# A change to a kernel

A Trainium2 kernel in Tile. Each change is traced through the code before it is run; then its result is given, and at the end why.

## The inputs

From the reference program:

~~~python
D_MODEL = 2048
BATCH = 1
SEQ = 256
DEPTH = 1
HEAD_DIM = 128
N_MIX_HEADS = D_MODEL // HEAD_DIM
A_HEADS = N_MIX_HEADS // 4
B_HEADS = (N_MIX_HEADS - A_HEADS) // 2
C_HEADS = N_MIX_HEADS - A_HEADS - B_HEADS
A_DK = HEAD_DIM
A_DV = HEAD_DIM
A_W = A_HEADS * A_DK
B_W = B_HEADS * HEAD_DIM
C_W = C_HEADS * HEAD_DIM
MIX_W = A_W + B_W + C_W
IN_SPLITS = [A_W, A_W, A_W, A_W, B_W, B_W, B_W, B_HEADS, C_W, C_W, C_W]
IN_COLS = sum(IN_SPLITS)
A_CHUNK = 64
B_Q_BLOCK = 128
C_BLOCK = 256
C_TOPK = 3
C_Q_BLOCK = 64
D_FF = 5632
CONV_W = 3
PLE_DIM = 256
EPS = 1e-6
TINY = 1e-30
NEG = -1e30
MIX_WIDTH = D_MODEL
ATTN_HEAD_DIM = 64
ATTN_WIDTH = MIX_WIDTH // 2
ATTN_HEADS = ATTN_WIDTH // ATTN_HEAD_DIM
DILATION_PATTERNS = ((128, 1), (512, 4), (2048, 16))
QBLK = 128
GLA_WIDTH = MIX_WIDTH - ATTN_WIDTH
GLA_HEADS = 4
GLA_KEY_WIDTH = GLA_WIDTH // 2
GLA_HEAD_DK = GLA_KEY_WIDTH // GLA_HEADS
GLA_HEAD_DV = GLA_WIDTH // GLA_HEADS
GLA_GATE_RANK = 16
GLA_GATE_TAU = 16.0
def setup_inputs(seed=0):
    out = dict(first_inputs(seed))
    for name, value in second_inputs(seed + 1).items():
        if name != "x":
            out[name + "_2"] = value
    return out
def setup_inputs(seed=0):
    import zlib
    import numpy as np
    out = dict(_drawn_inputs(seed))
    spreads = {}
    factors = {'attn_norm': 3.324,
     'fox_bf': 3.708,
     'hgrn_onorm': 7.82,
     'fox_qnorm': 8.0,
     'fox_knorm': 8.0,
     'moba_qnorm': 8.0,
     'moba_knorm': 8.0,
     'ffn_norm': 3.572,
     'conv_b': 8.0,
     'ple_norm': 200.0,
     'attn_norm_w_2': 4.369,
     'rel_bias_table_2': 13.458,
     'gla_gate_b_fwd_2': 6.519,
     'gla_gate_b_bwd_2': 6.834,
     'gla_norm_w_2': 22.958,
     'ffn_norm_w_2': 15.415,
     'final_norm_w_2': 22.344}
    for name, (base, spread) in spreads.items():
        noise = np.random.default_rng([zlib.crc32(name.encode()), seed]).standard_normal(out[name].shape)
        drawn = base * np.exp(spread * noise) if base else spread * noise
        out[name] = __import__('jax').numpy.asarray(drawn.astype(out[name].dtype))
    for name, factor in factors.items():
        out[name] = (out[name] * factor).astype(out[name].dtype)
    return out
~~~

## The kernel

This version passes the check below. Parts that the changes do not touch are left out, as marked.

~~~python
import math
from contextlib import ExitStack
from itertools import count
import numpy as np
import concourse.bass as bass
import concourse.tile as tile
from concourse import mybir
from concourse._compat import with_exitstack
F32 = mybir.dt.float32
F32R = mybir.dt.float32r
AF = mybir.ActivationFunctionType
ALU = mybir.AluOpType
AX = mybir.AxisListType
P = 128
T = 256
D = 2048
KT = D // P
NCH = D // 512
FF = 5632
KG = 2
EPS = 1e-6
TINY = 1e-30
NEG = -1e30
W_IN_SIZES = dict(aq=512, af=512, ai=512, ag=512, bq=768, bk=768, bv=768, bf=6, cq=768, ck=768, cv=768)
W_IN_ORDER = ["af", "aq", "ai", "ag", "bf", "bq", "bk", "bv", "cq", "ck", "cv"]
W_IN_WIDTHS = [512, 512, 512, 512, 262, 512, 512, 512, 512, 512, 512, 512, 512, 256]
# ... lines 27 to 29 left out
W_D = [512] * 4
W_FF = [512] * 11
class Weight:
    def __init__(self, ap, kt, widths):
        self.ap, self.kt, self.widths = ap, kt, widths
        self.base = [0]
        for n in widths:
            self.base.append(self.base[-1] + kt * P * n)
    def block(self, c, g):
        n = self.widths[c]
        sz = P * KG * n
        o = self.base[c] + g * sz
        return self.ap[o : o + sz].rearrange("(p f) -> p f", p=P)
@with_exitstack
def two_blocks_kernel(ctx: ExitStack, tc: tile.TileContext, A: dict, out: bass.AP):
    nc = tc.nc
    sb = ctx.enter_context(tc.tile_pool(name="sb", bufs=1))
    ps = ctx.enter_context(tc.tile_pool(name="ps", bufs=4, space=bass.MemoryType.PSUM))
    dr = ctx.enter_context(tc.tile_pool(name="dr", bufs=1, space=bass.MemoryType.DRAM))
    uid = count()
    def new(shape, tag, bufs, dt=F32):
        return sb.tile(shape, dt, tag=tag, bufs=bufs, name=f"{tag}_{next(uid)}")
    def t4k(dt=F32):
        return new([P, 1024], "t4k", 4, dt)
    def t2k():
        return new([P, 512], "t2k", 8)
    def t1k():
        return new([P, T], "t1k", 6)
    def col(n):
        return new([P, n], f"col{n}", 8)
    def chunk_tile(dt=F32):
        return new([P, 2, 512], "pj", 8, dt)
    def psum(tag="tp"):
        return ps.tile([P, 512], F32, tag=tag, bufs=4, name=f"{tag}_{next(uid)}")
    act, dve, pe, pool = nc.scalar.activation, nc.vector, nc.tensor, nc.gpsimd
    W = {
        "in": Weight(A["w_in"], 16, W_IN_WIDTHS),
        "out": Weight(A["w_out"], 16, W_D),
        "gate": Weight(A["w_gate"], 16, W_FF),
        "up": Weight(A["w_up"], 16, W_FF),
        "down": Weight(A["w_down"], 44, W_D),
        "pgate": Weight(A["w_ple_gate"], 16, W_D),
        "pproj": Weight(A["w_ple_proj"], 2, W_D),
        "in2": Weight(A["w_in_2"], 16, W_IN2_WIDTHS),
        "out2": Weight(A["w_out_2"], 16, W_D),
        "gate2": Weight(A["w_gate_2"], 16, W_FF),
        "up2": Weight(A["w_up_2"], 16, W_FF),
        "down2": Weight(A["w_down_2"], 44, W_D),
    }
    loads, ahead = count(), [False]
    def load_weight(w, c, g):
        deep = ahead[0] and next(loads) % 7 > 2
        raw = new([P, KG * 512], "t4k", 4) if deep else new([P, KG * 512], "raw", 3)
        nc.sync.dma_start(raw[:, : KG * w.widths[c]], w.block(c, g))
        return raw
    ident = new([P, P], "ident", 1)
# ... lines 86 to 98 left out
    CONV = [cols[:, 64 + 44 * i : 108 + 44 * i] for i in range(3)]
    CONVB = cols[:, 196:240]
    FQN, FKN, MQN, MKN = (cols[:, 240 + i : 241 + i] for i in range(4))
    mhalf = new([P, 16], "mhalf", 1)
    dve.memset(mhalf, -0.5)
    def split_weight(w, c, g, tiles=None):
        n = KG * w.widths[c]
        raw = early.pop(0) if early else load_weight(w, c, g)
        hi, lo = tiles or (new([P, KG * 512], "whi", 5, F32R), new([P, KG * 512], "wlo", 5, F32R))
        with tc.high_priority():
            act(hi[:, :n], raw[:, :n], AF.Copy)
            dve.tensor_tensor(lo[:, :n], raw[:, :n], hi[:, :n].bitcast(F32), op=ALU.subtract)
        return hi, lo
    side, tick = [], [0]
    def add_side(gen, after=0):
        side.append([tick[0] + after, gen])
    def pump(width=2):
        tick[0] += 1
        for entry in [e for e in side if e[0] <= tick[0]][:width]:
            wait = next(entry[1], None)
            if wait is None:
                side.remove(entry)
            else:
                entry[0] = tick[0] + wait
    def three_products(o, xhi, xlo, m, wh, wl, first, last):
        tok = slice(m * P, (m + 1) * P)
        pe.matmul(o, xhi[:, tok], wh, start=first, stop=False)
        pe.matmul(o, xhi[:, tok], wl, start=False, stop=False)
        pe.matmul(o, xlo[:, tok], wh, start=False, stop=last)
    def product(w, c, xs, k0=0, order=None, width=2):
        n = w.widths[c]
        acc = [psum("acc"), psum("acc")]
        groups = order if order is not None else list(range(len(xs) // KG))
        for gi, g in enumerate(groups):
            while any(x is None for x in xs[g * KG : g * KG + KG]):
                pump()
            hi, lo = split_weight(w, c, k0 // KG + g)
            for j in range(KG):
                xhi, xlo = xs[g * KG + j]
                first = gi == 0 and j == 0
                last = gi == len(groups) - 1 and j == KG - 1
                wh, wl = hi[:, j * n : (j + 1) * n], lo[:, j * n : (j + 1) * n]
                for m in range(2):
                    three_products(acc[m][:, :n], xhi, xlo, m, wh, wl, first, last)
            pump(width)
        return acc
    def stationary(src, tag, scale=None):
        hi = new([P, T], tag, 32, F32R)
        lo = new([P, T], tag, 32, F32R)
        if scale is None:
            act(hi, src, AF.Copy)
            dve.tensor_tensor(lo, src, hi.bitcast(F32), op=ALU.subtract)
        else:
            act(hi, src, AF.Copy, scale=scale)
            dve.scalar_tensor_tensor(lo, src, scale, hi.bitcast(F32), ALU.mult, ALU.subtract)
        return hi, lo
    def transpose_pair(views, dst=None):
        t = psum() if dst is None else dst
        for m, v in enumerate(views):
            pe.transpose(t[:, m * P : (m + 1) * P], v, ident)
        return t[:, :T]
    def norm_chunk(c, g, st):
        rows = [h[c][:, m] for m in range(2)]
        if st.rho is not None:
            rows = [t2k(), t2k()]
            for m in range(2):
                act(rows[m], h[c][:, m], AF.Copy, scale=st.rho[:, m : m + 1])
        for kk in range(4):
            if kk == 2:
                yield 1
            k = c * 4 + kk
            t = transpose_pair([rows[m][:, kk * P : (kk + 1) * P] for m in range(2)])
            st.xs[k] = stationary(t, "xT", g[:, k : k + 1])
        for m in range(2):
            junk = t2k()
            act(junk, h[c][:, m], AF.Square, accum_out=st.ssq[:, m, c : c + 1])
        if c == NCH - 1:
            token_r(st)
    class NormState:
        def __init__(self, rho=None):
            self.rho = rho
            self.ssq = new([P, 2, NCH], "ssq", 2)
            self.xs = [None] * KT
            self.r = new([P, 2], "r2", 2)
    def rsqrt_mean(ss, n, count_):
        ms = new([P, 16], "ms", 4)
        r = new([P, 16], "rs", 8)
        dve.tensor_scalar(ms[:, :n], ss, 1.0 / count_, EPS, ALU.mult, ALU.add)
        pool.tensor_tensor(r[:, :n], ms[:, :n], mhalf[:, :n], op=ALU.pow)
        return r[:, :n]
    def token_r(st):
        ss = new([P, 2], "ss2", 2)
        dve.tensor_reduce(ss, st.ssq, AX.X, ALU.add)
        ms = new([P, 2], "ms2", 2)
        dve.tensor_scalar(ms, ss, 1.0 / D, EPS, ALU.mult, ALU.add)
        pool.tensor_tensor(st.r, ms, mhalf[:, :2], op=ALU.pow)
        if st.rho is not None:
            inv = new([P, 2], "rinv", 2)
            dve.reciprocal(inv, st.rho)
            dve.tensor_tensor(st.r, st.r, inv, op=ALU.mult)
    def evacuate(acc, r, n=512, func=AF.Copy, dst=None):
        t = chunk_tile() if dst is None else dst
        for m in range(2):
            act(t[:, m, :n], acc[m][:, :n], func, scale=r[:, m : m + 1])
        return t
    def load_const(name, n, tag):
        t = new([P, n], tag, 1, A[name].dtype)
        nc.sync.dma_start(t[:, : A[name].shape[1]], A[name])
        return t
    def load_matrix(name, n, tag):
        src = A[name]
        t = new([P, n], tag, 1, F32R)
        w = src.shape[1]
        for o in range(0, w, 1024):
            e = min(o + 1024, w)
            raw = new([P, KG * 512], "raw", 3)
            nc.sync.dma_start(raw[:, : e - o], src[:, o:e])
            dve.tensor_copy(t[:, o:e], raw[:, : e - o])
        return t
    def load_row(ap, n, tag, bufs):
        t = new([P, n], tag, bufs)
        nc.sync.dma_start(t[:, : ap.shape[0]], ap.partition_broadcast(P))
        return t
# ... lines 222 to 224 left out
    xs, r = st.xs, st.r
# ... lines 226 to 233 left out
    dve.tensor_tensor(sm, sm, sm, op=ALU.subtract)
    lb, oml = t2k(), t2k()
    new([P, 16], "pad0", 1)
    def lower_bounds():
        t = psum()
        for j in range(4):
            pe.matmul(t[:, j * P : (j + 1) * P], sm[:, j : j + 1].broadcast_to([P, P]), ident, start=True, stop=True)
        act(lb, t, AF.Copy)
        act(oml, t, AF.Copy, scale=-1.0, bias=1.0)
        yield 1
    mix = [None] * KT
# ... lines 245 to 249 left out
    add_side(lower_bounds(), 5)
    acc = product(w, 0, xs, width=1)
    new([P, 16], "pad1", 1)
    negr = new([P, 2], "negr", 1)
# ... lines 254 to 262 left out
    f, s = v3(t4k()), v3(t4k())
    hk = chunk_tile()
    for m in range(2):
        act(f[:, m], acc[m], AF.Sigmoid, scale=r[:, m : m + 1])
        act(hk[:, m], acc[m], AF.Sigmoid, scale=negr[:, m : m + 1])
    dve.tensor_tensor(hk, hk, bc2(oml), op=ALU.mult)
    dve.tensor_tensor(f, f, bc2(oml), op=ALU.mult)
# ... lines 270 to 274 left out
    dve.scalar_tensor_tensor(f, s, -50.0 * math.log(2.0) * 2.0**-50, f, ALU.mult, ALU.add)
    ghi, glo = chunk_tile(F32R), chunk_tile(F32R)
    act(ghi, f, AF.Copy)
    dve.tensor_tensor(glo, f, ghi.bitcast(F32), op=ALU.subtract)
    def hgrn_head(hh):
# ... lines 280 to 283 left out
        for m in range(2):
# ... lines 285 to 289 left out
            e = t4k().rearrange("p (l t) -> p l t", l=8)
            for half in range(2):
                d = psum()
                cs = slice(m * P + half * 512, m * P + (half + 1) * 512)
                pe.matmul(d, ghi[:, m, hs], hm[:, cs], start=True, stop=False)
                pe.matmul(d, glo[:, m, hs], hm[:, cs], start=False, stop=True)
                act(e[:, half * 4 : half * 4 + 4], d.rearrange("p (l t) -> p l t", l=4), AF.Exp)
            qh = t4k().rearrange("p (l t) -> p l t", l=8)
            qs, ks = (slice(0, 8), slice(0, 7)) if m else (slice(1, 8), slice(0, 8))
# ... lines 299 to 310 left out
            if m == 1:
                pe.matmul(ap1[:, 3 * P : 4 * P], kx, qh[:, xi], start=True, stop=True)
                ax = new([P, P], "kx", 4)
                act(ax, ap1[:, 3 * P : 4 * P], AF.Copy)
            am = t4k()
            dve.tensor_tensor(am[:, :512], ap0, hmask[:, :512], op=ALU.mult)
# ... lines 317 to 334 left out
        yield 2
        mix[hh] = stationary(transpose_pair([o_sb[:, m] for m in range(2)]), "hid")
    hq = evacuate(product(w, 1, xs), r, func=AF.Silu)
    hv = evacuate(product(w, 2, xs), r)
    for hh in range(4):
        add_side(hgrn_head(hh), 6 * hh)
    hg = evacuate(product(w, 3, xs), r, func=AF.Silu)
    for hh in range(4):
        gs = hg[:, :, hh * P : (hh + 1) * P]
        dve.tensor_tensor(gs, gs, onorm[:, None, :].broadcast_to([P, 2, P]), op=ALU.mult)
    def head_norm(t, o, n):
        nh = n // P
        v = t[:, :, o : o + n].rearrange("p m (h d) -> p m h d", d=P)
        sq = t4k()[:, : 2 * n].rearrange("p (m h d) -> p m h d", m=2, d=P)
        dve.tensor_tensor(sq, v, v, op=ALU.mult)
        ss = col(8)
        dve.tensor_reduce(ss[:, : 2 * nh].rearrange("p (m h) -> p m h", m=2), sq, AX.X, ALU.add)
        rr = rsqrt_mean(ss[:, : 2 * nh], 2 * nh, P).rearrange("p (m h) -> p m h", m=2)
        for m in range(2):
            dve.tensor_tensor(v[:, m], v[:, m], rr[:, m, :, None].broadcast_to([P, nh, P]), op=ALU.mult)
    def softmax_rows(lg, parts):
        nm, sm, rc = col(2), col(2), col(2)
        for m, (a, b) in enumerate(parts):
            dve.tensor_reduce(nm[:, m : m + 1], lg[:, a:b], AX.X, ALU.max, negate=True)
            act(lg[:, a:b], lg[:, a:b], AF.Exp, bias=nm[:, m : m + 1], accum_out=sm[:, m : m + 1])
        dve.reciprocal(rc, sm)
        for m, (a, b) in enumerate(parts):
            dve.tensor_scalar(lg[:, a:b], lg[:, a:b], rc[:, m : m + 1], None, ALU.mult)
    def causal_weights(pts, i, qv, kv, gq, gk, make_bias):
        sub, btile = make_bias()
        qT, kT = t1k(), t1k()
        act(qT, transpose_pair(qv), AF.Copy, scale=gq)
        act(kT, transpose_pair(kv), AF.Copy, scale=gk)
        yield 1
        sp = psum()
        pe.matmul(sp[:, 0:P], qT[:, 0:P], kT[:, 0:P], start=True, stop=True)
        pe.matmul(sp[:, P : 3 * P], qT[:, P:T], kT, start=True, stop=True)
        lg = t2k()
        dve.scalar_tensor_tensor(
            lg[:, :384], sp[:, :384], P**-0.5, btile[:, :384], ALU.mult, ALU.subtract if sub else ALU.add
        )
        softmax_rows(lg, ((0, P), (P, 384)))
        yield 2
        pt = psum()
        for j in range(3):
            pe.transpose(pt[:, j * P : (j + 1) * P], lg[:, j * P : (j + 1) * P], ident)
        pts[i] = t2k()
        act(pts[i][:, :384], pt[:, :384], AF.Copy)
    def causal_values(pts, i, vv, idx):
        while pts[i] is None:
            yield 1
        o = psum()
        pe.matmul(o[:, 0:P], vv[0], pts[i][:, 0:P], start=True, stop=True)
        pe.matmul(o[:, P:T], vv[0], pts[i][:, P:T], start=True, stop=False)
        pe.matmul(o[:, P:T], vv[1], pts[i][:, T : 3 * P], start=False, stop=True)
        mix[idx] = stationary(o[:, :T], "hid")
    def tiles_of(t, o):
        return [t[:, m, o : o + P] for m in range(2)]
    c4 = evacuate(product(w, 4, xs), r, 262)
    lf = new([P, 2, 6], "lf", 1)
    dve.tensor_tensor(lf, c4[:, :, 0:6], fbf[:, None, 0:6].broadcast_to([P, 2, 6]), op=ALU.add)
    fa = new([P, 2, 6], "lfa", 1)
    dve.scalar_tensor_tensor(fa, lf, -1.0, lf, ALU.mult, ALU.min)
    act(fa, fa, AF.Exp)
    act(fa, fa, AF.Ln, bias=1.0)
    dve.scalar_tensor_tensor(lf, lf, 0.0, fa, ALU.min, ALU.subtract)
    head_norm(c4, 6, 256)
    fcum = new([P, 2, 6], "fcum", 1)
    def fox_cumsum():
        yield 1
        t = psum()
        pe.matmul(t[:, 0:6], umat, lf[:, 0], start=True, stop=True)
        pe.matmul(t[:, 6:12], ones, lf[:, 0], start=True, stop=False)
        pe.matmul(t[:, 6:12], umat, lf[:, 1], start=False, stop=True)
        dve.tensor_copy(fcum, t[:, 0:12].rearrange("p (m h) -> p m h", m=2))
    add_side(fox_cumsum())
    c5 = evacuate(product(w, 5, xs), r)
    head_norm(c5, 0, 512)
    c6 = evacuate(product(w, 6, xs), r)
    head_norm(c6, 0, 512)
    def fox_bias(hh):
        fb = psum()
        lb0 = lf[:, 0, hh : hh + 1].broadcast_to([P, P])
        lb1 = lf[:, 1, hh : hh + 1].broadcast_to([P, P])
        pe.matmul(fb[:, 0:P], lb0, umat, start=True, stop=True)
        pe.matmul(fb[:, P:T], lb0, ones, start=True, stop=False)
        pe.matmul(fb[:, P:T], lb1, umat, start=False, stop=True)
        bt = t2k()
        for m, (a, b) in enumerate(((0, P), (P, 384))):
            dve.scalar_tensor_tensor(
                bt[:, a:b], fb[:, : b - a], fcum[:, m, hh : hh + 1], foxmask[:, a:b], ALU.subtract, ALU.add
            )
        return True, bt
    def fox_weights(hh):
        q = tiles_of(c4, 6 + hh * P) if hh < 2 else tiles_of(c5, (hh - 2) * P)
        k = tiles_of(c6, hh * P) if hh < 4 else tiles_of(c7, (hh - 4) * P)
        add_side(causal_weights(fw_, hh, q, k, FQN, FKN, lambda: fox_bias(hh)), 4)
    fw_ = [None] * 6
    for hh in range(4):
        fox_weights(hh)
    c7 = evacuate(product(w, 7, xs), r)
    head_norm(c7, 0, 256)
    for hh in range(2):
        add_side(causal_values(fw_, hh, tiles_of(c7, 256 + hh * P), 4 + hh), 1)
    for hh in range(4, 6):
        fox_weights(hh)
    c8 = evacuate(product(w, 8, xs), r)
    for hh in range(2, 6):
        add_side(causal_values(fw_, hh, tiles_of(c8, (hh - 2) * P), 4 + hh), 1)
    def moba_bias(hh):
        bt = new([P, 384], "mbias", 2)
        nc.sync.dma_start(bt, A["moba_bias"][hh])
        return False, bt
    def moba_weights(hh):
        q = tiles_of(c9, hh * P) if hh < 4 else tiles_of(c10, (hh - 4) * P)
        k = tiles_of(c10, 256 + hh * P) if hh < 2 else tiles_of(c11, (hh - 2) * P)
        add_side(causal_weights(mw, hh, q, k, MQN, MKN, lambda: moba_bias(hh)), 4)
    mw = [None] * 6
    c9 = evacuate(product(w, 9, xs), r)
    head_norm(c9, 0, 512)
    c10 = evacuate(product(w, 10, xs), r)
    head_norm(c10, 0, 512)
    for hh in range(2):
        moba_weights(hh)
    c11 = evacuate(product(w, 11, xs), r)
    head_norm(c11, 0, 512)
    for hh in range(2, 6):
        moba_weights(hh)
    c12 = evacuate(product(w, 12, xs), r)
    for hh in range(4):
        add_side(causal_values(mw, hh, tiles_of(c12, hh * P), 10 + hh), 1)
    c13 = evacuate(product(w, 13, xs), r, 256)
    for hh in range(4, 6):
        add_side(causal_values(mw, hh, tiles_of(c13, (hh - 4) * P), 10 + hh), 1)
    def add_to_h(c, acc):
        for m in range(2):
            dve.tensor_tensor(h[c][:, m], h[c][:, m], acc[m], op=ALU.add)
    def residual_norm(w, xin, g, rho, order=None):
        st = NormState(rho)
        for c in range(NCH):
            add_to_h(c, product(w, c, xin, order=order if c == 0 else None))
            add_side(norm_chunk(c, g, st), 1)
        return st.xs, st.r
    ahead[0] = True
    xs, r = residual_norm(W["out"], mix, G_FFN, r)
    def strassen_operands(xs):
        sx = {}
        def make():
            for gp in MIXED:
                for k in range(gp * KG, gp * KG + KG):
                    while xs[k] is None or xs[k + 8] is None:
                        yield 1
                    yield 1
                    a, b = t1k(), t1k()
                    for t, (hi, lo) in ((a, xs[k]), (b, xs[k + 8])):
                        dve.tensor_tensor(t, hi.bitcast(F32), lo.bitcast(F32), op=ALU.add)
                    a11, a21, a12, a22 = a[:, :P], a[:, P:], b[:, :P], b[:, P:]
                    fm = t2k()
                    d, s2, s3, s4 = (fm[:, i * P : (i + 1) * P] for i in range(4))
                    dve.tensor_tensor(d, a21, a22, op=ALU.subtract)
                    dve.tensor_tensor(s2, d, a11, op=ALU.subtract)
                    dve.tensor_tensor(s3, a11, a21, op=ALU.subtract)
                    dve.tensor_tensor(s4, s2, a12, op=ALU.add)
                    x = chunk_tile(F32R)
                    act(x[:, 0], fm, AF.Copy)
                    dve.tensor_tensor(x[:, 1], fm, x[:, 0].bitcast(F32), op=ALU.subtract)
                    sx[k] = x
        add_side(make(), 1)
        return sx
    MIXED = (0, 2)
    def split_raw(raw):
        hi, lo = new([P, KG * 512], "whi", 5, F32R), new([P, KG * 512], "wlo", 5, F32R)
        act(hi, raw, AF.Copy)
        dve.tensor_tensor(lo, raw, hi.bitcast(F32), op=ALU.subtract)
        return hi, lo
    def pair_product(wa, wb, u, xs, sx):
        while any(k not in sx for gp in MIXED for k in range(gp * KG, gp * KG + KG)):
            pump()
        p1, q6, q5, q7 = (psum() for _ in range(4))
        p2, q4, q3, x22 = (psum("acc") for _ in range(4))
        ca, cb = chunk_tile(), chunk_tile()
        add, sub = ALU.add, ALU.subtract
        begun = set()
        def products(bank, st, wt, stop):
            (shi, slo), (hi, lo) = st, wt
            for j in range(KG):
                wh, wl = hi[:, j * 512 : (j + 1) * 512], lo[:, j * 512 : (j + 1) * 512]
                pe.matmul(bank, shi(j), wh, start=id(bank) not in begun, stop=False)
                begun.add(id(bank))
                pe.matmul(bank, shi(j), wl, start=False, stop=False)
                pe.matmul(bank, slo(j), wh, start=False, stop=stop and j == KG - 1)
        def plain(g, m):
            tok = slice(m * P, (m + 1) * P)
            return lambda j: xs[g * KG + j][0][:, tok], lambda j: xs[g * KG + j][1][:, tok]
        def mixed(gp, i):
            fs = slice(i * P, (i + 1) * P)
            return lambda j: sx[gp * KG + j][:, 0, fs], lambda j: sx[gp * KG + j][:, 1, fs]
        half = KT // KG // 2
        for gp in range(half):
            if gp not in MIXED:
                for w_, banks in ((wa, (p2, q4)), (wb, (q3, x22))):
                    for g in (gp, gp + half):
                        wt = split_weight(w_, u, g)
                        for m in range(2):
                            products(banks[m], plain(g, m), wt, g == KT // KG - 1)
                        if gp > MIXED[-1]:
                            pump(1)
                continue
            last = gp == MIXED[-1]
            b11, b12, b21, b22 = (load_weight(w_, u, g) for g in (gp, gp + half) for w_ in (wa, wb))
            with tc.high_priority():
                f11 = split_raw(b11)
                t1 = b11
                dve.tensor_tensor(t1, b11, b12, op=ALU.add)
                f21 = split_raw(b21)
                f22 = split_raw(b22)
                t3 = b12
                dve.tensor_tensor(t3, b12, b22, op=ALU.add)
            products(p1, plain(gp, 0), f11, last)
            products(p2, plain(gp + half, 0), f21, gp == half - 1)
            products(q3, mixed(gp, 3), f22, gp == half - 1)
            with tc.high_priority():
                ft1 = split_raw(t1)
                t2 = b22
                dve.tensor_tensor(t2, t1, b22, op=ALU.add)
                ft3 = split_raw(t3)
                t4 = b21
                dve.tensor_tensor(t4, t2, b21, op=ALU.add)
            products(q5, mixed(gp, 0), ft1, last)
            products(q7, mixed(gp, 2), ft3, last)
            with tc.high_priority():
                ft2 = split_raw(t2)
            products(q6, mixed(gp, 1), ft2, last)
            with tc.high_priority():
                ft4 = split_raw(t4)
            products(q4, plain(gp + half, 1), ft4, gp == half - 1)
            if last:
                act(ca[:, 0], p1, AF.Copy)
                dve.tensor_tensor(ca[:, 1], ca[:, 0], q6, op=add)
                dve.scalar_tensor_tensor(cb[:, 0], ca[:, 1], -1.0, q5, ALU.mult, add)
                dve.tensor_tensor(ca[:, 1], ca[:, 1], q7, op=add)
                dve.tensor_tensor(cb[:, 1], cb[:, 0], q7, op=sub)
        for t, bank in ((ca[:, 0], p2), (ca[:, 1], q4), (cb[:, 0], q3), (cb[:, 1], x22)):
            dve.tensor_tensor(t, t, bank, op=add)
        return ca, cb
    def conv_unit(u, xs, r, sx):
        if sx is None:
            gt = evacuate(product(W["gate"], u, xs), r)
            ut = evacuate(product(W["up"], u, xs), r)
        else:
            gt, ut = pair_product(W["gate"], W["up"], u, xs, sx)
            for t in (gt, ut):
                for m in range(2):
                    act(t[:, m], t[:, m], AF.Copy, scale=r[:, m : m + 1])
        def hidden(kk):
            i = u * 4 + kk
            t = psum()
            fs = slice(kk * P, (kk + 1) * P)
            tg = transpose_pair([gt[:, m, fs] for m in range(2)], t)
            tu = transpose_pair([ut[:, m, fs] for m in range(2)], t[:, T:])
            cv = t1k()
            act(cv, tg, AF.Identity, scale=CONV[2][:, i : i + 1], bias=CONVB[:, i : i + 1])
            dve.scalar_tensor_tensor(cv[:, 1:], tg[:, : T - 1], CONV[1][:, i : i + 1], cv[:, 1:], ALU.mult, ALU.add)
            dve.scalar_tensor_tensor(cv[:, 2:], tg[:, : T - 2], CONV[0][:, i : i + 1], cv[:, 2:], ALU.mult, ALU.add)
            act(cv, cv, AF.Gelu_apprx_tanh)
            dve.tensor_tensor(cv, cv, tu, op=ALU.mult)
            return stationary(cv, "hid")
        return hidden
    def swiglu_unit(u, xs, r, sx):
        if sx is None:
            sg = evacuate(product(W["gate2"], u, xs), r, func=AF.Silu)
            up = product(W["up2"], u, xs)
        else:
            sg, ut = pair_product(W["gate2"], W["up2"], u, xs, sx)
            for m in range(2):
                act(sg[:, m], sg[:, m], AF.Silu, scale=r[:, m : m + 1])
            up = [ut[:, m] for m in range(2)]
        for m in range(2):
            dve.scalar_tensor_tensor(sg[:, m], up[m], r[:, m : m + 1], sg[:, m], ALU.mult, ALU.mult)
        def hidden(kk):
            return stationary(transpose_pair([sg[:, m, kk * P : (kk + 1) * P] for m in range(2)]), "hid")
        return hidden
    def fill(hid, o, hidden, wait):
        if wait:
            yield 1
        for kk in range(4):
            hid[o + kk] = hidden(kk)
            yield 1
    def ffn(unit, down, xs, r, g):
        groups = [(0,), (1, 2), (3, 4), (5, 6), (7, 8)] + ([(9, 10)] if g is not None else [(9,), (10,)])
        prev = None
        st = NormState() if g is not None else None
        sx = strassen_operands(xs)
        def drain(u0, hid, chunks, last=False):
            for c in chunks:
                add_to_h(c, product(down, c, hid, k0=u0 * 4))
                if last:
                    add_side(norm_chunk(c, g, st), 1)
        for us in groups:
            hid = [None] * (4 * len(us))
            for i, u in enumerate(us):
                add_side(fill(hid, 4 * i, unit(u, xs, r, sx if u else None), u > 0))
                if prev is not None:
                    step = NCH // len(us)
                    drain(*prev, range(i * step, (i + 1) * step))
            prev = (us[0], hid)
        if g is None:
            return final_rows(down, *prev)
        drain(*prev, range(NCH), True)
        return st.xs, st.r
    xs, r = ffn(conv_unit, W["down"], xs, r, G_PLE)
    pt = v3(t2k())
    nc.sync.dma_start(pt, A["p"].rearrange("(m p) d -> p m d", p=P))
    px = [None, None]
    def ple_input():
        for k in range(2):
            px[k] = stationary(transpose_pair([pt[:, m, k * P : (k + 1) * P] for m in range(2)]), "hid")
            yield 1
    add_side(ple_input())
    st = NormState()
    for c in range(NCH):
        acc = product(W["pgate"], c, xs)
        sg = chunk_tile()
        for m in range(2):
            act(sg[:, m], acc[m], AF.Sigmoid, scale=r[:, m : m + 1])
        acc = product(W["pproj"], c, px)
        for m in range(2):
            dve.tensor_tensor(sg[:, m], sg[:, m], acc[m], op=ALU.mult)
            dve.tensor_tensor(h[c][:, m], h[c][:, m], sg[:, m], op=ALU.add)
        add_side(norm_chunk(c, G_ATTN2, st), 1)
    xs, r = st.xs, st.r
    tbl = new([33, 16], "tbl", 1)
    dve.memset(tbl, 1.0)
    nc.sync.dma_start(tbl[0:32], A["rel_bias_table_2"])
    oh = new([33, 512], "t2k", 8)
    nc.sync.dma_start(oh, A["mod_onehot"])
    vdr = dr.tile([16, 512], F32, name="vdr")
    def mod_bias_rows():
        yield 1
        vps = psum()
        pe.matmul(vps[0:16], tbl, oh, start=True, stop=True)
        vec = new([16, 512], "t2k", 8)
        act(vec, vps[0:16], AF.Copy)
        nc.sync.dma_start(vdr, vec)
    add_side(mod_bias_rows())
    ahead[0] = False
    mix = [None] * KT
    w = W["in2"]
    gm = load_matrix("gla_m", 1152, "cm")
    gmask = load_const("gla_mask", 896, "cmask")
    gw = new([17, 2, 512], "t4k", 4)
    nc.sync.dma_start(gw, A["gla_w"])
    c0 = evacuate(product(w, 0, xs), r, 288)
    rq = new([P, 2], "rq", 1)
    dve.tensor_scalar(rq, r, P**-0.5, None, ALU.mult)
    la = [None, None]
    def gla_gate(dd):
        lrt = new([17, T], "t1k", 6)
        dve.memset(lrt, 1.0)
        yield 1
        t = psum()
        for m in range(2):
            pe.transpose(t[0:16, m * P : (m + 1) * P], c0[:, m, dd * 16 : dd * 16 + 16], ident)
        dve.tensor_copy(lrt[0:16], t[0:16, :T])
        yield 1
        z, e = v3(t4k()), v3(t4k())
        for m in range(2):
            zp = psum()
            pe.matmul(zp, lrt[:, m * P : (m + 1) * P], gw[:, dd], start=True, stop=True)
            act(z[:, m], zp, AF.Copy)
        dve.scalar_tensor_tensor(e, z, -1.0, z, ALU.mult, ALU.min)
        act(e, e, AF.Exp)
        act(e, e, AF.Ln, bias=1.0)
        dve.scalar_tensor_tensor(z, z, 0.0, e, ALU.min, ALU.subtract)
        ghi, glo = chunk_tile(F32R), chunk_tile(F32R)
        act(ghi, z, AF.Copy)
        dve.tensor_tensor(glo, z, ghi.bitcast(F32), op=ALU.subtract)
        la[dd] = ghi, glo
    for dd in range(2):
        add_side(gla_gate(dd), 2 * dd)
    def split_evacuate(c, lo, hi):
        acc = product(w, c, xs)
        t = chunk_tile()
        for (a, b), (scale, func) in (((0, 256), lo), ((256, 512), hi)):
            for m in range(2):
                act(t[:, m, a:b], acc[m][:, a:b], func, scale=scale[:, m : m + 1])
        return t
    def gla_weights(pts, hh):
        hs = slice(hh * P, (hh + 1) * P)
        kv_ = tiles_of(c0, 32 + hh * P) if hh < 2 else tiles_of(c1, (hh - 2) * P)
        qv_ = tiles_of(c1, 256 + hh * P) if hh < 2 else tiles_of(c2, (hh - 2) * P)
        yield 3
        at = pts[hh] = t2k()
        cross0 = t1k()
        for m in range(2):
            qk = psum()
            pe.transpose(qk[:, 0:P], qv_[m], ident)
            pe.transpose(qk[:, P:T], kv_[m], ident)
            ig, il, ix, ineg = (0, 1, 2, 3) if m else (2, 3, 1, 0)
            ea = t4k().rearrange("p (d l t) -> p d l t", d=2, l=4)
            qa = t4k().rearrange("p (d l t) -> p d l t", d=2, l=4)
            qs, ks = (slice(0, 3), slice(1, 4)) if m else (slice(1, 4), slice(0, 4))
            for dd in range(2):
                d = psum()
                cs = slice(dd * 512 + m * P, dd * 512 + m * P + 384)
                pe.matmul(d[:, :384], la[dd][0][:, m, hs], gm[:, cs], start=True, stop=False)
                pe.matmul(d[:, :384], la[dd][1][:, m, hs], gm[:, cs], start=False, stop=True)
                e, q_ = ea[:, dd], qa[:, dd]
                d3 = d[:, :384].rearrange("p (l t) -> p l t", l=3)
                act(e[:, 1 - m : 4 - m], d3, AF.Exp)
                act(e[:, ineg], d3[:, 1 - m], AF.Exp, scale=-1.0)
                dve.tensor_tensor(q_[:, qs], e[:, qs], qk[:, None, 0:P].broadcast_to([P, 3, P]), op=ALU.mult)
                kb = qk[:, None, P:T].broadcast_to([P, ks.stop - ks.start, P])
                dve.tensor_tensor(e[:, ks], e[:, ks], kb, op=ALU.mult)
            yield 2
            ap_ = psum()
            for dd in range(2):
                b = dd * T
                pe.matmul(ap_[:, b : b + P], ea[:, dd, ineg], qa[:, dd, ig], start=True, stop=True)
                pe.matmul(ap_[:, b + P : b + T], ea[:, dd, il], qa[:, dd, il], start=True, stop=True)
            am = t2k()
            dve.tensor_tensor(am, ap_, gmask[:, :512], op=ALU.mult)
            dve.tensor_reduce(at[:, m * P : (m + 1) * P], am.rearrange("p (l t) -> p t l", l=4), AX.X, ALU.add)
            if m == 0:
                act(cross0[:, 0:P], ea[:, 0, ix], AF.Copy)
                act(cross0[:, P:T], qa[:, 1, ix], AF.Copy)
            else:
                cp = psum()
                pe.matmul(cp[:, 0:P], cross0[:, 0:P], qa[:, 0, ix], start=True, stop=True)
                pe.matmul(cp[:, P:T], ea[:, 1, ix], cross0[:, P:T], start=True, stop=True)
                act(at[:, T:512], cp[:, :T], AF.Copy)
            yield 1
    def gla_values(pts, hh, vt, vo, gt, go):
        while pts[hh] is None:
            yield 1
        at = pts[hh]
        vm = [vt[:, m, vo : vo + T] for m in range(2)]
        ss = col(2)
        os_ = new([P, 2, T], "t2k", 8)
        for m in range(2):
            o = psum()
            pe.matmul(o[:, :T], at[:, m * P : (m + 1) * P], vm[m], start=True, stop=False)
            cross = at[:, T : 3 * P] if m else at[:, 3 * P : 512]
            pe.matmul(o[:, :T], cross, vm[1 - m], start=False, stop=True)
            act(os_[:, m], o[:, :T], AF.Copy)
            junk = t1k()
            act(junk, os_[:, m], AF.Square, accum_out=ss[:, m : m + 1])
        ro = rsqrt_mean(ss, 2, T)
        for m in range(2):
            dve.scalar_tensor_tensor(
                os_[:, m], os_[:, m], ro[:, m : m + 1], gt[:, m, go : go + T], ALU.mult, ALU.mult
            )
        yield 2
        for j in range(2):
            mix[8 + 2 * hh + j] = stationary(
                transpose_pair([os_[:, m, j * P : (j + 1) * P] for m in range(2)]), "hid"
            )
    def gain(t, o, hh):
        g = load_row(A["gla_norm_w_2"][hh * T : (hh + 1) * T], 384, "mbias", 2)
        v = t[:, :, o : o + T]
        dve.tensor_tensor(v, v, g[:, None, :T].broadcast_to([P, 2, T]), op=ALU.mult)
    copy_r, copy_rq, silu_r = (r, AF.Copy), (rq, AF.Copy), (r, AF.Silu)
    c1 = split_evacuate(1, copy_r, copy_rq)
    gw_ = [None] * 4
# ... lines 799 to 815 left out
    def mod_at(hp, which):
        o = which * 1024 + hp * P + 256
        return mc[o // 512], o % 512
    def mod_bias(hh):
        bt = new([P, 384], *(("mbias", 2), ("mbias", 2), ("foxmask", 1), ("cmask", 1))[hh % 4])
        row = vdr[hh : hh + 1, :]
        nc.sync.dma_start(bt, bass.AP(row.tensor, row.offset, [[1, P], [1, 384]]))
        return bt
    def mod_weights(all_pts, hp):
        (qc, qo), (kc, ko) = mod_at(hp, 0), mod_at(hp, 1)
        bts = [mod_bias(hp * 2 + a) for a in range(2)]
        qT, kT = t1k(), t1k()
        act(qT, transpose_pair(tiles_of(qc, qo)), AF.Copy)
        act(kT, transpose_pair(tiles_of(kc, ko)), AF.Copy)
        yield 1
        pts = all_pts[hp] = chunk_tile()
        sps = [psum(), psum()]
        for m in range(2):
# ... lines 834 to 839 left out
        for a in range(2):
            bt = bts[a]
            lg = t2k()
            for m in range(2):
                ms = slice(m * T, (m + 1) * T)
# ... lines 845 to 850 left out
        for a in range(2):
            pt = psum()
            for kb in range(2):
                for m in range(2):
# ... lines 855 to 858 left out
                    )
            act(pts[:, a], pt, AF.Copy)
    def mod_values(all_pts, hp):
        while all_pts[hp] is None:
# ... lines 863 to 866 left out
        for kb in range(2):
            for a in range(2):
# ... lines 869 to 874 left out
                )
        mix[hp] = stationary(o[:, :T], "hid")
    mc = [c6]
    for c in (7, 8):
# ... lines 879 to 891 left out
    for hp in range(2, 6):
        add_side(mod_values(pw, hp), 1)
    mc.append(evacuate(product(w, 12, xs), r, 256))
    for hp in range(6, 8):
        add_side(mod_values(pw, hp), 1)
    ahead[0] = True
    xs, r = residual_norm(W["out2"], mix, G_FFN2, r, order=[4, 5, 6, 7, 0, 1, 2, 3])
    def final_rows(down, u0, hid):
        ahead[0] = False
        ov = out.rearrange("(m p) d -> m p d", p=P)
        tags = [("pj", 8)] * 8 + [("t4k", 4)] * 4 + [("whi", 5)] * 2 + [("wlo", 5)] * 2
        store = [new([P, KG * 512], t, n, F32R) for t, n in tags]
        blocks, gains = {}, []
        while any(x is None for x in hid):
            pump()
        for m in range(2):
            ss = new([P, NCH], "ssf", 2)
            for c in range(NCH):
                acc = psum("acc")
                if m == 0:
                    fw = new([P, 512], "t2k", 8)
                    nc.sync.dma_start(fw, A["final_norm_w_2"][c * 512 : (c + 1) * 512].partition_broadcast(P))
                    gains.append(fw)
                for g in range(2):
# ... lines 916 to 918 left out
                    for j in range(KG):
                        wh, wl = hi[:, j * 512 : (j + 1) * 512], lo[:, j * 512 : (j + 1) * 512]
                        three_products(acc, *hid[g * KG + j], m, wh, wl, g + j == 0, g + j == 2)
                hm_ = h[c][:, m]
                dve.tensor_tensor(hm_, hm_, acc, op=ALU.add)
                act(t2k(), hm_, AF.Square, accum_out=ss[:, c : c + 1])
                if c < NCH - 1:
                    dve.tensor_tensor(hm_, hm_, gains[c], op=ALU.mult)
# ... lines 927 to 929 left out
            for c in range(NCH):
                hm_ = h[c][:, m]
                if c == 0:
                    act(hm_, hm_, AF.Copy, scale=rr)
                elif c < NCH - 1:
                    dve.tensor_scalar(hm_, hm_, rr, None, ALU.mult)
# ... lines 936 to 939 left out
def _pack(w, widths, parts=None):
    if parts is not None:
        w = np.concatenate([w[:, a:b] for a, b in parts], axis=1)
    k = w.shape[0]
    out, o = [], 0
    for n in widths:
        b = w[:, o : o + n].reshape(k // (P * KG), KG, P, n).transpose(0, 2, 1, 3)
        out.append(np.ascontiguousarray(b).reshape(-1))
        o += n
    return np.concatenate(out)
def _column_parts(sizes, order):
    off, o = {}, 0
    for name, n in sizes.items():
        off[name] = (o, o + n)
        o += n
    return [off[name] for name in order]
def _constants():
# ... lines 957 to 960 left out
    lev, masks = [], []
    for half in (64, 32, 16, 8, 4, 2, 1):
        mid = (t // (2 * half)) * 2 * half + half
        lev.append(np.where(t >= mid, (j >= mid) & (j <= t), (j > t) & (j < mid)))
        smid = (j // (2 * half)) * 2 * half + half
        masks.append((smid == mid) & (j < mid) & (t >= mid))
    c["hg_m"] = np.concatenate([j > t] + lev + [j <= t], axis=1).astype(f)
# ... lines 968 to 975 left out
    same = (j // 64) == (t // 64)
# ... lines 977 to 988 left out
    mult = (n <= 64).astype(int) + (rel % 4 == 0) + (rel % 16 == 0)
# ... lines 990 to 1024 left out
def kernel(**inputs):
# ... lines 1026 to 1029 left out
    aps = {
        n[3:]: nc.dram_tensor(n, v.shape, mybir.dt.from_np(v.dtype), kind="ExternalInput").ap()
        for n, v in arrays.items()
    }
    out = nc.dram_tensor("out", (T, D), F32, kind="ExternalOutput").ap()
    with tile.TileContext(nc) as tc:
        two_blocks_kernel(tc, aps, out)
    res = run_bass_kernel_spmd(nc, [arrays], core_ids=[0])
    return res.results[0]["out"].reshape(1, T, D)
~~~

## The check

Each version is built for the chip and then run in the instruction-level simulator with its race detector on. The run must end, and the outputs must be finite and agree with the reference within bounds. A version can fail by a data race, a semaphore race, a deadlock, NaN or inf, wrong values, a read of memory that it has not written, or a refusal by the build. The simulator fills memory that was never written with NaN and refuses most reads of bytes that still belong to an earlier tile. Tile gives a tile its slot at its first write; tiles of one tag take their slots in the order in which the code first writes them, while other ready work may be reordered; a deadlock over slots is found when the kernel is built.

## Change 1, to the kernel above

~~~diff
--- before.py
+++ after.py
@@ -501,7 +501,7 @@
                     sx[k] = x
         add_side(make(), 1)
         return sx
-    MIXED = (0, 2)
+    MIXED = (0, 1, 2)
     def split_raw(raw):
         hi, lo = new([P, KG * 512], "whi", 5, F32R), new([P, KG * 512], "wlo", 5, F32R)
         act(hi, raw, AF.Copy)
@@ -512,7 +512,6 @@
             pump()
         p1, q6, q5, q7 = (psum() for _ in range(4))
         p2, q4, q3, x22 = (psum("acc") for _ in range(4))
-        ca, cb = chunk_tile(), chunk_tile()
         add, sub = ALU.add, ALU.subtract
         begun = set()
         def products(bank, st, wt, stop):
@@ -542,56 +541,55 @@
                 continue
             last = gp == MIXED[-1]
             b11, b12, b21, b22 = (load_weight(w_, u, g) for g in (gp, gp + half) for w_ in (wa, wb))
+            t1, t2, t3, t4 = b11, b22, b12, b21
+            nc.gpsimd.dma_start(t3, wb.block(u, gp + half), accum_op=add)
             with tc.high_priority():
                 f11 = split_raw(b11)
-                t1 = b11
-                dve.tensor_tensor(t1, b11, b12, op=ALU.add)
+            nc.gpsimd.dma_start(t1, wb.block(u, gp), accum_op=add)
+            with tc.high_priority():
                 f21 = split_raw(b21)
                 f22 = split_raw(b22)
-                t3 = b12
-                dve.tensor_tensor(t3, b12, b22, op=ALU.add)
             products(p1, plain(gp, 0), f11, last)
             products(p2, plain(gp + half, 0), f21, gp == half - 1)
             products(q3, mixed(gp, 3), f22, gp == half - 1)
             with tc.high_priority():
+                ft3 = split_raw(t3)
                 ft1 = split_raw(t1)
-                t2 = b22
-                dve.tensor_tensor(t2, t1, b22, op=ALU.add)
-                ft3 = split_raw(t3)
-                t4 = b21
-                dve.tensor_tensor(t4, t2, b21, op=ALU.add)
+                dve.tensor_tensor(t2, t1, b22, op=add)
+            products(q7, mixed(gp, 2), ft3, last)
             products(q5, mixed(gp, 0), ft1, last)
-            products(q7, mixed(gp, 2), ft3, last)
             with tc.high_priority():
+                dve.tensor_tensor(t4, t2, b21, op=add)
                 ft2 = split_raw(t2)
             products(q6, mixed(gp, 1), ft2, last)
             with tc.high_priority():
                 ft4 = split_raw(t4)
             products(q4, plain(gp + half, 1), ft4, gp == half - 1)
             if last:
-                act(ca[:, 0], p1, AF.Copy)
-                dve.tensor_tensor(ca[:, 1], ca[:, 0], q6, op=add)
-                dve.scalar_tensor_tensor(cb[:, 0], ca[:, 1], -1.0, q5, ALU.mult, add)
-                dve.tensor_tensor(ca[:, 1], ca[:, 1], q7, op=add)
-                dve.tensor_tensor(cb[:, 1], cb[:, 0], q7, op=sub)
-        for t, bank in ((ca[:, 0], p2), (ca[:, 1], q4), (cb[:, 0], q3), (cb[:, 1], x22)):
+                ca, cb = [t2k(), t2k()], [t2k(), t2k()]
+                act(ca[0], p1, AF.Copy)
+                dve.tensor_tensor(ca[1], ca[0], q6, op=add)
+                dve.scalar_tensor_tensor(cb[0], ca[1], -1.0, q5, ALU.mult, add)
+                dve.tensor_tensor(ca[1], ca[1], q7, op=add)
+                dve.tensor_tensor(cb[1], cb[0], q7, op=sub)
+        for t, bank in ((ca[0], p2), (ca[1], q4), (cb[0], q3), (cb[1], x22)):
             dve.tensor_tensor(t, t, bank, op=add)
         return ca, cb
     def conv_unit(u, xs, r, sx):
         if sx is None:
-            gt = evacuate(product(W["gate"], u, xs), r)
-            ut = evacuate(product(W["up"], u, xs), r)
+            gt, ut = (evacuate(product(W[n], u, xs), r) for n in ("gate", "up"))
+            gt, ut = ([t[:, m] for m in range(2)] for t in (gt, ut))
         else:
             gt, ut = pair_product(W["gate"], W["up"], u, xs, sx)
             for t in (gt, ut):
                 for m in range(2):
-                    act(t[:, m], t[:, m], AF.Copy, scale=r[:, m : m + 1])
+                    act(t[m], t[m], AF.Copy, scale=r[:, m : m + 1])
         def hidden(kk):
             i = u * 4 + kk
             t = psum()
             fs = slice(kk * P, (kk + 1) * P)
-            tg = transpose_pair([gt[:, m, fs] for m in range(2)], t)
-            tu = transpose_pair([ut[:, m, fs] for m in range(2)], t[:, T:])
+            tg = transpose_pair([gt[m][:, fs] for m in range(2)], t)
+            tu = transpose_pair([ut[m][:, fs] for m in range(2)], t[:, T:])
             cv = t1k()
             act(cv, tg, AF.Identity, scale=CONV[2][:, i : i + 1], bias=CONVB[:, i : i + 1])
             dve.scalar_tensor_tensor(cv[:, 1:], tg[:, : T - 1], CONV[1][:, i : i + 1], cv[:, 1:], ALU.mult, ALU.add)
@@ -603,16 +601,16 @@
     def swiglu_unit(u, xs, r, sx):
         if sx is None:
             sg = evacuate(product(W["gate2"], u, xs), r, func=AF.Silu)
+            sg = [sg[:, m] for m in range(2)]
             up = product(W["up2"], u, xs)
         else:
-            sg, ut = pair_product(W["gate2"], W["up2"], u, xs, sx)
+            sg, up = pair_product(W["gate2"], W["up2"], u, xs, sx)
             for m in range(2):
-                act(sg[:, m], sg[:, m], AF.Silu, scale=r[:, m : m + 1])
-            up = [ut[:, m] for m in range(2)]
-        for m in range(2):
-            dve.scalar_tensor_tensor(sg[:, m], up[m], r[:, m : m + 1], sg[:, m], ALU.mult, ALU.mult)
+                act(sg[m], sg[m], AF.Silu, scale=r[:, m : m + 1])
+        for m in range(2):
+            dve.scalar_tensor_tensor(sg[m], up[m], r[:, m : m + 1], sg[m], ALU.mult, ALU.mult)
         def hidden(kk):
-            return stationary(transpose_pair([sg[:, m, kk * P : (kk + 1) * P] for m in range(2)]), "hid")
+            return stationary(transpose_pair([sg[m][:, kk * P : (kk + 1) * P] for m in range(2)]), "hid")
         return hidden
     def fill(hid, o, hidden, wait):
         if wait:
~~~

### Trace

1. Hunks in order.
   - `MIXED = (0, 1, 2)`: six `sx` keys (k = 0..5) instead of four, so six "pj" tiles of 8. gp 1 moves to the mixed path.
   - `ca, cb = chunk_tile(), chunk_tile()` leaves the head of `pair_product`.
   - b11, b12, b21, b22 (tags "raw" 3, "t4k" 4): `t1` and `t3` are formed by `nc.gpsimd.dma_start(..., accum_op=add)` from DRAM; `t2` and `t4` stay on VectorE.
   - ft3/q7 now precede ft1/q5, and the `t4` add moves (tags "whi"/"wlo", 5 each).
   - `ca` and `cb` become lists of two `t2k()` each, allocated under `if last`.
   - `conv_unit` and `swiglu_unit` index lists `t[m]` instead of `t[:, m]`.

2. Does every bank still start once and stop once? `half` = 16//2//2 = 4, so gp runs 0, 1, 2 mixed and 3 plain. At gp 0, p1, p2, q3, q5, q7, q6 and q4 each get `start=id(bank) not in begun` true. x22 starts at gp 3, g = 3, m = 1, with wb. `last` is gp == 2 and stops p1, q7, q5, q6. p2, q4, q3 and x22 stop at gp 3 with `g == KT // KG - 1`, g = 7. At gp 0..2 `gp == half - 1` is false, so nothing stops early. The blocks used are g = 0..2 with 4..6, then 3 and 7: all eight, once each.

3. Are the sums the same? The generator yields b11 = wa(gp), b12 = wb(gp), b21 = wa(gp+4), b22 = wb(gp+4). The old `t3` was b12 + b22; the new one is b12 += `wb.block(u, gp + half)`, the same data as b22. The old `t1` was b11 + b12; the new one is b11 += `wb.block(u, gp)`, the data b12 was loaded from, so it no longer matters that b12 already holds `t3`. `t2 = t1 + b22` follows both DMAs and the split f22. `t4 = t2 + b21` follows f21, and `ft2 = split_raw(t2)` reads b22, which the `t4` add does not write.

4. Is the accumulating DMA legal? The Trainium skill's DMA page ties accumulation to GpSimd-issued DMAs, and this one is on `nc.gpsimd`. The destination is SBUF [128, 1024] fp32. The source is `ap[o : o + sz]` with sz = 128·2·512, viewed [128, 1024]. All widths in W_FF are 512, so shapes agree. `load_weight` fills the same tiles from the same array on `nc.sync`, a path that page says cannot cast, so dtypes agree. Each destination element is named once.

5. Does anything race with the accumulate? The same page warns that another write landing between its read and its write is lost. b12 is written by the sync load, then by the accumulate. b11 is written by its load, read by f11 (`act` and the subtract), then accumulated. These accesses are to tracked tiles: load to accumulate is write after write, f11 to accumulate is write after read, and ft1/ft3 read after write. Tile emits a semaphore wait for each across queues, and a completed DMA count means the data has landed. The two accumulates go to different tiles. DRAM is only read.

6. Can the weight slots lock? With `ahead[0]` true, `next(loads) % 7 > 2` gives three "raw" and four "t4k" in any seven consecutive loads, so four live blocks always fit. Their last readers are the splits ft1, ft3, ft2 and ft4, none of which needs a later load. "whi" order is f11, f21, f22, ft3, ft1, ft2, ft4. The first five fill the slots. ft2 needs f11 back, which is freed by `products(p1, ...)`, dependent only on f11 and old tiles. ft4 needs f21, freed by `products(p2, ...)`. The reordering closes no cycle.

7. Can "pj" lock? Six `sx` tiles stay live through unit 10. Unit 0 of the first feed-forward adds gt and ut from `evacuate`, making 8 of 8. In the second only `sg` is added, making 7. The earlier attention chunks are last read by generators that filled `mix` or that made the weights for those that did, and `residual_norm` consumed all of `mix`. Later units use no "pj" now, since `ca` and `cb` moved. Had they remained, 6 + 2 + 2 would exceed 8. `store` in `final_rows` uses all 8; its first writes are partly left out, but unit 10 has already made its last `sx` reads in code order.

8. Can "t2k" (8 slots) lock, with four per unit of `conv_unit` held until `fill` ends? The tight place is entering unit 2. After unit 1, `drain` runs two chunks with hid length 4, so two groups each and 4 pumps: the `fill` wait, then kk 0, 1, 2. kk 3 is pumped only at gp 3 of unit 2, after `if last`. So unit 1's four tiles are live when unit 2 takes four: 4 + 4 = 8.
   - kk 3 needs a "tp" bank. p1, q6, q5 and q7 hold all four until the `if last` block evacuates them, and that block needs the four new slots. With a ninth live tile this would be a cycle; does one exist?
   - `norm_chunk` holds `rows` over `yield 1`, but those xs were complete before unit 0's product ended. `fm` is read at once, with no yield before its last reader. The feed-forward's own NormState has rho None, and its `norm_chunk` is added only in the final drain.
   - `pt`, `oh` and `vec` belong between the feed-forwards and are consumed there.
   So exactly 8 fit.

9. Other trips of step 8. Unit 3: unit 2 had 4 pumps in drain, leaving kk 3; unit 1's kk 3 ran in the first gp 3 pump of unit 2, so again 4 + 4. For later groups, `prev` holds two units, so drain gives 2·4 = 8 pumps and `fill` is done before the next unit. Unit 10 alone in the second feed-forward follows 16 pumps. In `final_rows`, `while any(x is None for x in hid): pump()` finishes the fill before the four `fw` tiles are taken, so unit 10's four are already read in code order.

10. PSUM: "tp" is held by p1, q6, q5, q7 until gp 2 ends, and `pump(1)` runs only at `gp > MIXED[-1]`, i.e. gp 3, after the evacuation code. "acc" needs four banks; earlier accumulators were already read in code order, such as by `evacuate`, by `add_to_h`, by the `up` multiply or by the last add loop of an earlier `pair_product`.

11. Combination: ca[0] = p1; ca[1] = p1 + q6; cb[0] = q5 − ca[1]; ca[1] += q7; cb[1] = cb[0] − q7; then p2, q4, q3, x22 are added. It is line for line the old algebra. All four are written under `if last`, which always occurs before the final loop. Each VectorE op reads one PSUM input.

12. List views: `gt, ut = ([t[:, m] ...] for t in (gt, ut))` evaluates the old pair first. `up` in `swiglu_unit` is `cb` or the accumulator list, both indexed by m. `hidden` slices `[:, fs]` on [128, 512] views. Could precision fail? The adds are fp32 and three quarters of the contraction is mixed instead of half, with the same hi/lo splits, so error grows only modestly.

13. Weighing: no fault was met. The riskiest new access is the accumulate into b12/b11, closed by tile tracking around `nc.gpsimd.dma_start(t3, ...)` and `f11 = split_raw(b11)`. The tightest resource is "t2k", closed at exactly 8. Residual doubt lies in that zero margin and in fp32 error. The forecast is a pass.

Verdict before the run: it passes the check (chance of passing: 84 in 100).

### Result

The version passed the check. It also gave the right result on a Trainium2 chip.

## Why change 1 passed

A near version deadlocked:

~~~text
DeadlockException: Deadlock detected!
Tile mbias_2850_12446 (needed by I-12447, InstDMACopy from kernel.py::220) is waiting for a slot of tag 'mbias' of pool 'sb' (bufs=2); all of that tag's slots are held by mbias_2807_12255, mbias_2849_12443.
Tile pj_1140_4717 (needed by I-4719, InstActivation from kernel.py::570) is waiting for a slot of tag 'pj' of pool 'sb' (bufs=8); all of that tag's slots are held by pj_1011_4140, pj_1018_4170, pj_1025_4200, pj_1032_4230, pj_1039_4260, pj_1046_4290, pj_1050_4311, pj_1077_4460.
[cut]
~~~

From that version to this one (the hunks that bear on the fault; one other is left out):

~~~diff
--- before.py
+++ after.py
@@ -567,28 +567,28 @@
             products(q4, plain(gp + half, 1), ft4, gp == half - 1)
             if last:
-                ca, cb = chunk_tile(), chunk_tile()
-                act(ca[:, 0], p1, AF.Copy)
-                dve.tensor_tensor(ca[:, 1], ca[:, 0], q6, op=add)
-                dve.scalar_tensor_tensor(cb[:, 0], ca[:, 1], -1.0, q5, ALU.mult, add)
-                dve.tensor_tensor(ca[:, 1], ca[:, 1], q7, op=add)
-                dve.tensor_tensor(cb[:, 1], cb[:, 0], q7, op=sub)
-        for t, bank in ((ca[:, 0], p2), (ca[:, 1], q4), (cb[:, 0], q3), (cb[:, 1], x22)):
+                ca, cb = [t2k(), t2k()], [t2k(), t2k()]
+                act(ca[0], p1, AF.Copy)
+                dve.tensor_tensor(ca[1], ca[0], q6, op=add)
+                dve.scalar_tensor_tensor(cb[0], ca[1], -1.0, q5, ALU.mult, add)
+                dve.tensor_tensor(ca[1], ca[1], q7, op=add)
+                dve.tensor_tensor(cb[1], cb[0], q7, op=sub)
+        for t, bank in ((ca[0], p2), (ca[1], q4), (cb[0], q3), (cb[1], x22)):
             dve.tensor_tensor(t, t, bank, op=add)
         return ca, cb
     def conv_unit(u, xs, r, sx):
         if sx is None:
-            gt = evacuate(product(W["gate"], u, xs), r)
-            ut = evacuate(product(W["up"], u, xs), r)
+            gt, ut = (evacuate(product(W[n], u, xs), r) for n in ("gate", "up"))
+            gt, ut = ([t[:, m] for m in range(2)] for t in (gt, ut))
         else:
             gt, ut = pair_product(W["gate"], W["up"], u, xs, sx)
             for t in (gt, ut):
                 for m in range(2):
-                    act(t[:, m], t[:, m], AF.Copy, scale=r[:, m : m + 1])
+                    act(t[m], t[m], AF.Copy, scale=r[:, m : m + 1])
         def hidden(kk):
             i = u * 4 + kk
             t = psum()
             fs = slice(kk * P, (kk + 1) * P)
-            tg = transpose_pair([gt[:, m, fs] for m in range(2)], t)
-            tu = transpose_pair([ut[:, m, fs] for m in range(2)], t[:, T:])
+            tg = transpose_pair([gt[m][:, fs] for m in range(2)], t)
+            tu = transpose_pair([ut[m][:, fs] for m in range(2)], t[:, T:])
             cv = t1k()
             act(cv, tg, AF.Identity, scale=CONV[2][:, i : i + 1], bias=CONVB[:, i : i + 1])
~~~

The likeliest break was slot exhaustion when unit 1 follows unit 0. With `MIXED = (0, 1, 2)`, six `sx` tiles of tag "pj" stay live, and unit 0 of the first feed-forward adds `gt` and `ut`: 8 of 8. No `drain` runs between these units because `prev` is None, and `pair_product` first pumps unit 0's `fill` in its gp 3 blocks, after the `if last` code.

The near version took `ca, cb = chunk_tile(), chunk_tile()` there. Its message shows `pj_1140_4717` waiting for a slot, with eight holders. By the code these are likely the six `sx` tiles and unit 0's pair. Releasing that pair needs `hidden`, whose `psum()` needs a "tp" bank. All four are held by p1, q6, q5 and q7 until `act(ca[:, 0], p1, AF.Copy)` and its neighbours run, and those need the slot. That is a cycle. The `mbias` line is likely a knock-on.

`ca, cb = [t2k(), t2k()], [t2k(), t2k()]` moves the four halves to "t2k", where unit 1 finds room. Entering unit 2 or 3 costs 4 + 4 = 8 of 8. The deciding rule, that a tile waits for a free slot of its tag, is in the check's text and the message; the counts come from the code.

The trace in hindsight. The forecast was right. Steps 7 and 8 decided it: 6 + 2 = 8 "pj" tiles after unit 0, "6 + 2 + 2 would exceed 8" had `ca` and `cb` stayed there, and 4 + 4 = 8 of "t2k". Step 8 also described the "tp" bank cycle, though for "t2k" at unit 2; the near run met the same cycle for "pj", likely at unit 1.

Step 6 is false in "Their last readers are the splits ft1, ft3, ft2 and ft4": b11 is last read by `dve.tensor_tensor(t2, t1, b22, op=add)`, after ft1. Its conclusion stands.

The result settles the zero margin in "t2k" and the doubt about precision. Step 7 noted that `final_rows` is partly left out.

To carry over. When a change keeps more tiles of a tag live across generator-driven work, count that tag's slots at each point where a new tile is first written before the pump that frees the old ones. Include the PSUM banks that the freeing work itself needs.
